# A change to a kernel

A Trainium2 kernel in raw Bass. Each change is traced through the code before it is run; then its result is given, and at the end why.

## The inputs

From the reference program:

~~~python
D_MODEL = 1024
BATCH = 1
SEQ = 512
DEPTH = 2
CHUNK = 64
N_MIXERS = 2
RET_HEADS = 4
RET_DK = D_MODEL // RET_HEADS
RET_DV = 2 * RET_DK
RET_QK = RET_HEADS * RET_DK
RET_VW = RET_HEADS * RET_DV
ROPE_BASE = 10000.0
ATT_HEADS = 16
ATT_DH = D_MODEL // ATT_HEADS
PAST_CHUNKS = 8
BAND_PAST = PAST_CHUNKS * CHUNK
BAND = (PAST_CHUNKS + 1) * CHUNK
MAX_REL = 256
REL_TABLE = MAX_REL + CHUNK
D_FF = 4 * D_MODEL
EPS = 1e-6
DEPTH_2 = 1
HEAD_DIM = 64
A_HEADS = 4
B_HEADS = 4
C_HEADS = 8
C_KV_HEADS = 2
A_W = A_HEADS * HEAD_DIM
B_W = B_HEADS * HEAD_DIM
C_QW = C_HEADS * HEAD_DIM
C_KVW = C_KV_HEADS * HEAD_DIM
N_BRANCH = 3
IN_SIZES = (A_W, A_W, A_W, B_W, B_W, B_W, B_HEADS, C_QW, C_KVW, C_KVW, D_MODEL, D_MODEL, D_MODEL)
IN_COLS = sum(IN_SIZES)
MOBA_BLOCK = 256
MOBA_TOPK = 3
Q_BLOCK = 128
WINDOW = 128
NUM_BUCKETS = 32
MAX_DISTANCE = 4096
D_FF_2 = 2816
CONV_WIDTH = 3
NEG = -1e30
SCALE = HEAD_DIM ** -0.5
_drawn_inputs = setup_inputs
def setup_inputs(seed=0):
    out = dict(first_inputs(seed))
    for name, value in second_inputs(seed + 1).items():
        if name != "x":
            out[name + "_2"] = value
    return out
def setup_inputs(seed=0):
    import zlib
    import numpy as np
    out = dict(_drawn_inputs(seed))
    spreads = {}
    factors = {'ret_gn_g': 4.621,
     'att_rel_bias': 23.024,
     'b_f_2': 22.136,
     'sinks_2': 7.701,
     'conv_b_2': 4.025,
     'mlp_norm_g': 4.037,
     'ln1_2': 3.106,
     'ln2_2': 3.851}
    for name, (base, spread) in spreads.items():
        noise = np.random.default_rng([zlib.crc32(name.encode()), seed]).standard_normal(out[name].shape)
        drawn = base * np.exp(spread * noise) if base else spread * noise
        out[name] = __import__('jax').numpy.asarray(drawn.astype(out[name].dtype))
    for name, factor in factors.items():
        out[name] = (out[name] * factor).astype(out[name].dtype)
    return out
~~~

## The kernel

This version passes the check below. Parts that the changes do not touch are left out, as marked.

~~~python
from contextlib import ExitStack
import numpy as np
import concourse.bass as bass
from concourse import mybir
F32 = mybir.dt.float32
F32R = mybir.dt.float32r
ALU = mybir.AluOpType
ACT = mybir.ActivationFunctionType
P = 128
S = 512
D = 1024
KT = D // P
# ... lines 13 to 16 left out
UNIT = 1024
RING = 4
LEAD = 3
RH, RK, RV, CH = 4, 256, 512, 64
# ... lines 21 to 23 left out
HEAD, WINDOW = 64, 128
FF2 = 2816
PAIRS = FF2 // P
GROUPS = [6, 6, 6, 4]
SCALE = HEAD ** -0.5
NORMS, BOTH = 7, 4
PAD = 240
STRIP = 640
C_MIX0, C_MLP0, C_MIX1, C_MLP1, C_FIN, C_LN1, C_LN2, C_LNF = [8 * n for n in range(8)]
C_BOTH = -1
# ... lines 34 to 37 left out
U_RET = 12 + 3 * 16 + 4
U_MLP = 64
U_ATT = 2 + 8 + 14 + 8
# ... lines 41 to 44 left out
HALF = S // 2
N_UNITS = U_RET + U_MLP + U_ATT + U_MLP + U_HEADS + U_MERGE + U_WO + U_GLU
P_AT, P_W = [0, 128, 384, 768], [128, 256, 384, 512]
T_AT, T_W = [0, 512, 896, 1152], [512, 384, 256, 128]
CP_AT, CP_W = [0, 128, 384, 640], [128, 256, 256, 256]
# ... lines 50 to 55 left out
QK_HI_OF = [6, 6, 6, 6, 6, 2, 2, 2]
QK_HI = [0, 6, 12, 18, 24, 30, 32, 34]
GATE_STEPS = {8: 0, 10: 1, 12: 2, 13: 3, 14: 4, 15: 5}
# ... lines 59 to 64 stand in the diff
        self.b, self.a, self.i = b, a, i
    def __add__(self, n):
        return Lin(self.b + n, self.a, self.i)
    def __sub__(self, n):
        return self + -n
    def __mul__(self, n):
        return Lin(self.b * n, self.a * n, self.i)
    def __floordiv__(self, n):
        assert self.a % n == 0
        return Lin(self.b // n, self.a // n, self.i)
    def __mod__(self, n):
        assert self.a % n == 0
        return self.b % n
    def val(self):
        if not self.a or self.i is None:
            return self.b
        x = self.i if self.a == 1 else self.i * self.a
        return x + self.b if self.b else x
    def fold(self, m):
        return Lin(self.b % m, self.a, self.i)
    def positive(self):
        return self.b > 0 or bool(self.a)
def lin(x):
    return x if isinstance(x, Lin) else Lin(x)
# ... lines 89 to 96 left out
        for (of, count), c in zip(waits, counts):
# ... lines 98 to 101 left out
class Place:
    def __init__(self):
        self.u, self.pe, self.t = Lin(0), Lin(0), Lin(0)
    def enter(self, i, du, dpe, dt):
        self.start = [self.u.b, self.pe.b, self.t.b]
        self.per = [du, dpe, dt]
        self.u, self.pe, self.t = (Lin(b, a, i) for b, a in zip(self.start, self.per))
# ... lines 109 to 112 left out
    def step(self, pe=1, t=1):
        self.u, self.pe, self.t = self.u + 1, self.pe + pe, self.t + t
def wait(eng, sem, count):
    count = lin(count)
    assert count.b > 0 or not count.a, count.b
    if count.positive():
        eng.wait_ge(sem, count.val())
def build(nc, stream, x_t, cols, wf, f_bias, sinks, rel_pad, rel_2, c_rope, c_decay, c_sq, c_tri, c_sel,
# ... lines 121 to 123 left out
    with ExitStack() as ctx:
        def sb(name, shape, dt=F32):
            return ctx.enter_context(nc.sbuf_tensor(name, shape, dt))
        def sem(name):
            return ctx.enter_context(nc.semaphore(name))
        raw = sb("raw", [P, RING, UNIT])
# ... lines 130 to 134 left out
        arena = sb("arena", [P, 17 * S])
# ... lines 136 to 143 left out
        w_hi = sb("w_hi", [P, RING, UNIT], F32R)
        w_lo = sb("w_lo", [P, RING, UNIT], F32R)
        x_hi = sb("x_hi", [P, KT, S], F32R)
        x_lo = sb("x_lo", [P, KT, S], F32R)
        arena_r = sb("arena_r", [P, 29 * S], F32R)
        colv = sb("colv", [P, N_COLS])
        small = sb("small", [P, 12, 16])
        banks = [ctx.enter_context(nc.psum_tensor(f"bank{n}", [P, S], F32)) for n in range(8)]
        def f_at(tile, n=1):
            return arena[:, tile * S:(tile + n) * S]
        def r_at(tile, n=1):
            return arena_r[:, tile * S:(tile + n) * S]
        def f32(ap):
            return ap.bitcast(F32)
# ... lines 158 to 163 left out
        sums = [small[:, 5, 4 * n:4 * n + 4] for n in range(2)]
# ... lines 165 to 187 left out
        raw_landed = [sem(f"raw_landed{n}") for n in range(RING)]
        hi_ready = sem("hi_ready")
        lo_ready = sem("lo_ready")
        products_done = sem("products_done")
# ... lines 192 to 232 left out
        y_scaled = sem("y_scaled")
        y_ready = sem("y_ready")
# ... lines 235 to 242 stand in the diff
                self.scores = sem(f"{n}_scores")
                self.biased = sem(f"{n}_biased")
# ... lines 245 to 307 left out
        rv_h = [r_at(8 + n) for n in range(4)]
        rv_l = [r_at(12 + n) for n in range(4)]
        rp_h, rp_l = arena_r[:, 16 * S:16 * S + 1280], arena_r[:, 16 * S + 1280:16 * S + 2560]
        ry_h = [r_at(21 + n) for n in range(4)]
        ry_l = [r_at(25 + n) for n in range(4)]
        y_home = lambda last: (rqk_h, rqk_l) if last else (ry_h, ry_l)
        onehot_sb = arena[0:BUCKETS + 2, 8 * S:8 * S + STRIP]
        strip_sb = arena[0:12, 10 * S:10 * S + STRIP]
# ... lines 316 to 323 stand in the diff
        vf = arena[:, 9 * S:17 * S].rearrange("p (a t d) -> p a t d", a=8, t=TT)
        of = [f_at(9 + n) for n in range(KT)]
        sq2 = [f_at(9 + n) for n in range(4)]
        acc2 = f_at(13)
        def pair_tile(pair, a=0, b=P):
            if not pair.a:
                return arena[a:b, (9 + pair.b) * S:(10 + pair.b) * S]
            return arena[a:b, bass.ds((pair * S + 9 * S).val(), S)]
# ... lines 332 to 364 left out
        def _(sp):
# ... lines 366 to 381 left out
            for th in range(2):
                for m in range(KT // 2):
                    wait(sp, out_ready, KT * th + 2 * m + 2)
                    rows = out[2 * m * P:(2 * m + 2) * P, th * HALF:(th + 1) * HALF]
# ... lines 386 to 389 left out
        def _(pe):
            at = Place()
            def mm3(dst, left, right, start, stop, check=True):
                (lh, ll), (rh, rl) = left, right
                kw = {} if check else {"skip_group_check": True}
                pe.matmul(dst, lh, rh, start=start, stop=False, **kw)
                pe.matmul(dst, lh, rl, start=False, stop=False, **kw)
                return pe.matmul(dst, ll, rh, start=False, stop=stop, **kw)
# ... lines 398 to 401 left out
            def proj(src=xs, n=KT, first=None, hooks={}, bank=None):
                slot = at.u % RING
                wait(pe, lo_ready, at.u + 1)
                rotating = bank is None
                if rotating:
                    bank = banks[at.t % 2]
                    wait(pe, tile_read, at.t - 1)
                for k in range(n):
                    if k in hooks:
                        hooks[k]()
                    if first:
                        for s, base in first:
                            wait(pe, s, lin(base) + (k + 1))
                    m = mm3(bank[:, :], w_at(slot, k * P, k * P + P), src(k), k == 0, k == n - 1)
                m.then_inc(products_done, 1)
                at.step(1, 1 if rotating else 0)
            def token_major(kk, hooks={}, banks_read=None, tiles=None):
                slot = at.u % RING
# ... lines 420 to 461 left out
            def two_tiles(src, first=None, hook=None):
                slot = at.u % RING
# ... lines 464 to 531 left out
            with pe.Fori(0, RH - 2) as i:
                at.enter(i, 16, 20, 16)
                ret_head(Lin(1, 1, i), False)
                at.leave(RH - 2)
# ... lines 536 to 559 stand in the diff
                    places = [(2, 0), (2, 128), (3, 0), (3, 256)]
                else:
                    places = [(2, 0), (4, 0), (2, 128), (3, 0)]
# ... lines 563 to 574 left out
            def turn(sm, hd, par, kind):
# ... lines 576 to 578 left out
                for j in (0, 1, 3, 2):
# ... lines 580 to 582 left out
                    for t in range(j, min(j + 2, TT) if window else TT):
                        k0 = 0 if not window else (t + 1) * P - CP_W[t]
                        src = (CP_AT if window else P_AT)[t] + j * P - k0
# ... lines 586 to 634 left out
            with pe.Fori(0, 2) as i:
                at.enter(i, 4, 4, 4)
                for j in range(4):
                    att_step(Lin(5 + j, 4, i), j % 2)
                at.leave(2)
            for s in range(13, 17):
# ... lines 641 to 647 stand in the diff
            proj(first=[(xl_ready, 40)], hooks={7: lambda: mean_square(BOTH)})
            proj(hooks={4: lambda: spread_rms(BOTH)})
            for kk in range(4):
                token_major(kk, {0: spread_first} if kk == 1 else {})
            proj()
            pe.wait_ge(wf_l, 1)
            for k in range(KT):
                m = mm3(banks[2][0:4, :], (wf_hi[:, k, :], wf_lo[:, k, :]), (x_hi[:, k, :], x_lo[:, k, :]),
# ... lines 656 to 713 left out
            def branches(c):
                slot = at.u % RING
# ... lines 716 to 765 left out
            def mean_half(th):
                bank, cols = banks[2 - 2 * th], (2 * th, 2 * th + 1)
# ... lines 768 to 781 left out
            for th in range(2):
                a, b = th * HALF, (th + 1) * HALF
                for j in range(KT):
                    n = KT * th + j
                    if th == 0:
                        wait(pe, lo_ready, u0 + j // 2 + 1)
# ... lines 788 to 799 left out
                    m.then_inc(products_done, 1)
# ... lines 801 to 805 left out
        @block.scalar
        def _(act):
# ... lines 808 to 814 stand in the diff
                u = at.u + ahead
# ... lines 816 to 822 stand in the diff
            def hi_of(j, gain, ready, count):
                wait(act, ready, count)
                act.activation(x_hi[:, j, :], h[:, j, :], ACT.Copy, scale=gain_of(gain, j)).then_inc(xh_ready, 1)
            def hi_and_square(q, n, j, gain, ready, count):
                hi_of(j, gain, ready, count)
                if j >= 4:
                    wait(act, acc_sum, 6 * n + max(1, j - 4))
                act.activation(sq[:, j % 4, :], h[:, j, :], ACT.Square).then_inc(sq_ready, 1)
                if n == BOTH:
                    if j >= 4:
                        wait(act, sum2, max(1, j - 4))
                    act.activation(sq2[j % 4], h[:, j, :], ACT.Square, scale=col(C_FIN + j)).then_inc(sq2_ready, 1)
            def square_only(n, j, ready, count):
                wait(act, ready, count)
# ... lines 837 to 943 left out
            def last_tiles(q, n, gain, per_unit, final=False):
                for j in range(KT):
                    if j % per_unit == 0:
                        split()
                        at.u = at.u + 1
                    at.pe, at.t = at.pe + 1, at.t + 1
                    if final:
                        square_only(n, j, tile_read, at.t)
# ... lines 952 to 976 stand in the diff
                    done += len(part)
                    hold(act, (sm.biased, hd * 4 + done), *([(sm.negmax, hd - 7)] if window else []))
                    for t in part:
                        a, w = (CP_AT[t], CP_W[t]) if window else (P_AT[t], P_W[t])
                        act.activation(pf[par][:, a:a + w], pf[par][:, a:a + w], ACT.Exp, bias=nm[par][:, t:t + 1],
                                       scale=-1.0, accum_out=sums[par][:, t:t + 1]).then_inc(sm.exp, 1)
            def turned_his(sm, hd, window=False):
                wait(act, sm.turned, hd + 1)
                places = TURNED_WINDOW if window else TURNED
                for j, (b, o) in enumerate(places):
                    a, w = (CT_AT[j], CT_W[j]) if window else (T_AT[j], T_W[j])
                    act.activation(pt_h[:, a:a + w], banks[b][:, o:o + w], ACT.Copy).then_inc(sm.turned_hi, 1)
            def q_hi(sm, half):
                a = HEAD * half
                act.activation(q_st[half][a:a + HEAD, :], af[0][a:a + HEAD, :], ACT.Copy).then_inc(sm.qk_hi, 1)
            def k_hi(sm, half):
                a = HEAD * half
                for b in (HEAD - a, a):
                    act.activation(kh_st[half][b:b + HEAD, :], af[1][a:a + HEAD, :], ACT.Copy).then_inc(sm.qk_hi, 1)
            def o_part(sm, dst, half):
                lo = HEAD * half
                act.activation(dst, banks[7][HEAD - lo:2 * HEAD - lo, :], ACT.Copy).then_inc(sm.o_part, 1)
            def out_hi(pair):
                hold(act, (att.o, pair * 2 + 2))
                act.activation(ao_h[pair.b] if not pair.a else arena_r[:, bass.ds((pair * S + 15 * S).val(), S)],
                               pair_tile(pair), ACT.Copy).then_inc(xh_ready, 1)
            def att_step(s, head_par, unit=False, late=True, early=True, pair=None, half=False, ended=None,
# ... lines 1004 to 1022 left out
                if late:
                    lo = HEAD * head_par
# ... lines 1025 to 1039 left out
            for c in range(2):
# ... lines 1041 to 1043 left out
                wait(act, products_done, at.pe)
# ... lines 1045 to 1052 left out
            with act.Fori(0, 2) as i:
                at.enter(i, 4, 4, 4)
# ... lines 1055 to 1058 left out
            for s in range(13, 17):
                att_step(Lin(s), (s + 1) % 2, early=s < 16, pair=Lin((s - 1) // 2), half=True,
# ... lines 1061 to 1069 stand in the diff
                split()
                at.step()
            wait(act, tile_read, at.t)
# ... lines 1073 to 1075 left out
            for kk in range(4):
                split()
                at.step(1, 0)
            wait(act, products_done, at.pe)
# ... lines 1080 to 1082 left out
            act.activation(wf_hi[:, :, :], wf_raw[:, :, :], ACT.Copy).then_inc(wf_h, 1)
# ... lines 1084 to 1086 left out
            act.activation(value_hi(hc), two_heads(banks[3][:, :]), ACT.Copy).then_inc(hyb_vh, 1)
            for s in range(-1, 17):
# ... lines 1089 to 1112 left out
                if s >= 1:
                    hd = s - 1
                    lo = HEAD * (hd % 2)
# ... lines 1116 to 1220 left out
        def _(dve):
# ... lines 1222 to 1224 left out
            def split(ahead=LEAD):
                if next_split_made[0]:
                    next_split_made[0] = False
                    return
                u = at.u + ahead
                if u.a == 0 and u.b >= N_UNITS:
                    return
                wait(dve, hi_ready, u + 1)
                s = u % RING
                dve.tensor_tensor(w_lo[:, s, :], raw[:, s, :], f32(w_hi[:, s, :]), ALU.subtract).then_inc(lo_ready, 1)
            def x_lo_of(q, j, gain):
                wait(dve, xh_ready, 8 * q + j + 1)
                g = gains_2[:, j:j + 1] if gain == C_BOTH else col(gain + j)
                dve.scalar_tensor_tensor(x_lo[:, j, :], h[:, j, :], g, f32(x_hi[:, j, :]),
                                         ALU.mult, ALU.subtract).then_inc(xl_ready, 1)
# ... lines 1240 to 1269 left out
            def add_tile(j):
                wait(dve, products_done, at.pe)
                dve.tensor_tensor(h[:, j, :], banks[(at.t - 1) % 2][:, :], h[:, j, :], ALU.add).then_inc(tile_read, 1)
# ... lines 1273 to 1303 left out
            def rotate(hd, x, part, between=None):
                wait(dve, products_done, at.pe)
                src = banks[(at.t - 1) % 2][:, :]
# ... lines 1307 to 1393 left out
            def last_tiles(q, gain, per_unit):
                if q is None:
                    for j in range(KT):
                        split()
                        at.step()
                        add_tile(j)
                    return
                for j in range(KT):
                    if j % per_unit == 0:
                        split()
                        at.u = at.u + 1
                    at.pe, at.t = at.pe + 1, at.t + 1
                    add_tile(j)
                    if j:
# ... lines 1408 to 1437 stand in the diff
                places = [(2, 0), (2, 128), (3, 0), (3, 256)] if window else [(2, 0), (4, 0), (2, 128), (3, 0)]
                for part in WHOLE if window else sm.parts:
                    for t in part:
# ... lines 1441 to 1444 left out
                        elif kind == "key":
# ... lines 1446 to 1448 left out
                        dve.tensor_tensor_reduce(pf[par][:, a:a + w], banks[b][:, o:o + w], bt, -1.0, HIGHEST,
                                                 ALU.add, ALU.min, nm[par][:, t:t + 1]).then_inc(sm.biased, 1)
# ... lines 1451 to 1454 left out
            def turned_los(sm, hd, window=False):
                places = TURNED_WINDOW if window else TURNED
                for j, (b, o) in enumerate(places):
                    a, w = (CT_AT[j], CT_W[j]) if window else (T_AT[j], T_W[j])
                    wait(dve, sm.turned_hi, hd * 4 + ((2, 2, 4, 4) if window else (1, 4, 4, 4))[j])
                    dve.tensor_tensor(pt_l[:, a:a + w], banks[b][:, o:o + w], f32(pt_h[:, a:a + w]),
                                      ALU.subtract).then_inc(sm.turned_lo, 1)
            def inverse(sm, hd, par):
                done = 0
                for part in sm.parts:
                    done += len(part)
                    t0, t1 = min(part), max(part) + 1
# ... lines 1467 to 1487 left out
            def o_sum(sm, dst, half):
                lo = HEAD * half
                dve.tensor_tensor(dst, banks[7][lo:lo + HEAD, :], dst, ALU.add).then_inc(sm.o, 1)
            def out_lo(pair):
                wait(dve, xh_ready, pair + (24 + 1))
                hi, lo = (ao_h[pair.b], ao_l[pair.b]) if not pair.a else (
                    arena_r[:, bass.ds((pair * S + n * S).val(), S)] for n in (15, 23))
                dve.tensor_tensor(lo, pair_tile(pair), f32(hi), ALU.subtract).then_inc(xl_ready, 1)
            def att_step(s, head_par, unit=False, late=True, early=True, pair=None, half=None, ended=None,
# ... lines 1497 to 1523 left out
                if late:
                    lo = HEAD * head_par
# ... lines 1526 to 1550 left out
            with dve.Fori(0, 2) as i:
                at.enter(i, 4, 4, 4)
# ... lines 1553 to 1555 left out
                at.leave(2)
            for s in range(13, 17):
                att_step(Lin(s), (s + 1) % 2, early=s < 16, pair=Lin((s - 1) // 2), half=s - 13,
# ... lines 1559 to 1566 stand in the diff
            make_diag(r_first).then_inc(first_diag, 1)
            first_pair(hyb, 1)
            for kk in range(4):
                split()
                at.step(1, 0)
                if kk == 1:
# ... lines 1573 to 1577 left out
            for t in range(TT):
                wait(dve, hyb_vh, t + 1)
                dve.scalar_tensor_tensor(value_lo(hv[t]), two_heads(banks[4 + t][:, :]), rcol[:, t:t + 1],
                                         f32(value_hi(hv[t])), ALU.mult, ALU.subtract).then_inc(hyb_vl, 1)
            dve.wait_ge(wf_h, 1)
            dve.tensor_tensor(wf_lo[:, :, :], wf_raw[:, :, :], f32(wf_hi[:, :, :]), ALU.subtract).then_inc(wf_l, 1)
# ... lines 1584 to 1593 left out
            for s in range(-1, 17):
# ... lines 1595 to 1634 left out
                if s >= 1:
                    lo = HEAD * ((s - 1) % 2)
# ... lines 1637 to 1649 left out
            def merged_lo(c):
                wait(dve, xh_ready, c + (48 + 1))
                if c.a:
                    hi, lo = (arena_r[:, bass.ds((c * S + n * S).val(), S)] for n in (16, 24))
                else:
                    hi, lo = mg_h[c.b], mg_l[c.b]
# ... lines 1656 to 1712 left out
            def product(pair):
                par = pair.b % 2
                wait(dve, silu_done, pair + 1)
                wait(dve, conv_2, pair * 2 + 2)
                dve.tensor_tensor(sf[par], cy[2 * par], cy[2 * par + 1], ALU.mult).then_inc(s_ready, 1)
# ... lines 1718 to 1798 left out
        def _(pool):
# ... lines 1800 to 1830 left out
            def y_los(hd, last=False):
                yh, yl = y_home(last)
                for c in range(4):
                    wait(pool, y_hi, hd * 4 + (c + 1))
                    pool.tensor_tensor(yl[c], oc[c], f32(yh[c]), ALU.subtract).then_inc(y_lo, 1)
            def ret_head(hd, first):
# ... lines 1837 to 1840 left out
                for n in range(4):
                    wait(pool, rope_hi, hd * 4 + (n + 1))
                    pool.tensor_tensor(rqk_l[n], qkf[n % 2], f32(rqk_h[n]), ALU.subtract).then_inc(rope_lo, 1)
# ... lines 1844 to 1848 left out
                for k, (src, ready) in enumerate(((oc, ret_o), ([sq[:, c, :] for c in range(4)], gn_sq))):
                    wait(pool, ready, hd * 4 + 2)
                    pool.tensor_tensor(acc[:, :], src[0], src[1], ALU.add).then_inc(gn_sum, 1)
                    for c in (2, 3):
                        wait(pool, ready, hd * 4 + (c + 1))
                        wait(pool, gn_sum, hd * 6 + (3 * k + c - 1))
                        pool.tensor_tensor(acc[:, :], acc[:, :], src[c], ALU.add).then_inc(gn_sum, 1)
            ret_head(Lin(0), True)
            with pool.Fori(0, RH - 1) as i:
                ret_head(Lin(1, 1, i), False)
# ... lines 1859 to 1867 stand in the diff
                for n, part in enumerate(WHOLE if window else sm.parts):
                    hold(pool, (sm.rinv, inverted + (n + 1)))
                    for t in part:
# ... lines 1871 to 1873 left out
            def toeplitz(sm, hd, table, row, offset, w):
                wait(pool, sm.biased, 4 * (hd - 1) if hd >= 2 else 0)
                src = bass.AP(table.tensor, row * P * STRIP + offset + P - 1, [[STRIP - 1, P], [1, w]])
                pool.dma_start(bias[hd % 2][:, 0:w], src).then_inc(sm.bias[hd % 2], 16)
            def mask_chunks(hd):
                last = bias[hd % 2][:, S - P:S]
                pool.wait_ge(att.bias[hd % 2], 16 * (hd // 2 + 1))
                pool.tensor_tensor(last, last, f32(sqr[:, 1, :]), ALU.add).then_inc(bias_masked, 1)
# ... lines 1882 to 1885 left out
            for hd in range(AH):
                if hd + 1 < AH:
                    mask_chunks(hd + 1)
                normalise(att, hd, hd % 2)
# ... lines 1890 to 1895 stand in the diff
            pool.dma_start(sel_sb, c_sel).then_inc(tri_landed, 16)
            pool.wait_ge(strip_spread, 16 * 12)
            def hyb_bias(hd):
                if hd < 4:
                    toeplitz(hyb, hd, strips, hd, 0, S)
                elif 8 <= hd < 16:
# ... lines 1902 to 1908 left out
            for th in range(2):
                a, b = th * HALF, (th + 1) * HALF
                for k in range(6):
# ... lines 1912 to 1914 left out
                    pool.tensor_tensor(acc[:, a:b], acc[:, a:b] if k else sq[:, 0, a:b], sq[:, (k + 1) % 4, a:b],
                                       ALU.add).then_inc(acc_sum, 1)
def rope_tables():
    half = RK // 2
# ... lines 1919 to 1921 left out
def decay_tables():
    m, n = np.arange(P)[:, None], np.arange(S)[None, :]
    seen = m // CH <= n // CH
# ... lines 1925 to 1931 left out
def bucket_table():
    f = np.float32
    ahead = 511 - np.arange(STRIP)
# ... lines 1935 to 1944 left out
def units(a):
    out = []
    def tile(w, at):
        u = features(w, slice(at, at + P), w.shape[0] // P)
        out.append(np.pad(u, ((0, 0), (0, UNIT - u.shape[1]))))
    def tokens(w, at, kks=range(4)):
        for kk in kks:
            out.append(w[kk * 256:(kk + 1) * 256, at:at + S].reshape(2, P, S).transpose(1, 0, 2).reshape(P, UNIT))
    def halves(w, cs=range(4)):
        for c in cs:
            part = w[:, c * 256:(c + 1) * 256].reshape(4, P, 2, P)
            out.append(part.transpose(1, 2, 0, 3).reshape(P, UNIT))
    def head_out(hd, cs=range(4)):
        halves(a["ret_w_out"][0][hd * RV:(hd + 1) * RV], cs)
    def mlp(n):
# ... lines 1960 to 1967 stand in the diff
            tokens(w, 2 * D, range(2))
        for at in (hd * RK, hd * RK + P, D + hd * RK, D + hd * RK + P):
            tile(w, at)
        tokens(w, 2 * D + hd * RV, range(0 if hd else 2, 4))
# ... lines 1972 to 2013 left out
    rows = np.concatenate([pair - qc for pair in pairs])
# ... lines 2015 to 2026 left out
    def down(g):
        done = sum(GROUPS[:g])
# ... lines 2029 to 2076 left out
~~~

## The check

Each version is built for the chip and then run in the instruction-level simulator with its race detector on. The run must end, and the outputs must be finite and agree with the reference within bounds. A version can fail by a data race, a semaphore race, a deadlock, NaN or inf, wrong values, a read of memory that it has not written, or a refusal by the build. The simulator fills memory that was never written with NaN and refuses most reads of bytes that still belong to an earlier tile.

## Change 1, to the kernel above

~~~diff
--- before.py
+++ after.py
@@ -59,6 +59,18 @@
 SINK_OF = [j + 4 * half for j in range(4) for half in range(2)]
 WHOLE, HALVES = [(0, 1, 2, 3)], [(3, 2), (1, 0)]
 PARTS = {"att": HALVES, "hyb": HALVES}
+QUARTER, BLOCK = S // 2, UNIT // 2
+B11, T1, B21, B22, T2, T3, T4 = range(7)
+def nth_a11(n):
+    return max(5 * n, 1)
+def nth_s1(n):
+    return 5 * n + 2
+def nth_a12(n):
+    return 5 * n + 3
+def nth_s2(n):
+    return 5 * n + 4
+def nth_s3(n):
+    return min(5 * n + 6, 20)
 BIAS_COUNT = [16, 16, 32, 32, None, None, None, None] + [48 + 16 * (n // 2) for n in range(8)]
 class Lin:
     def __init__(self, b, a=0, i=None):
@@ -235,8 +247,13 @@
         y_hi = sem("y_hi")
         y_lo = sem("y_lo")
         u_ready = sem("u_ready")
-        u_hi = sem("u_hi")
-        u_lo = sem("u_lo")
+        combo_sum = sem("combo_sum")
+        combo_hi = sem("combo_hi")
+        combo_lo = sem("combo_lo")
+        block_sum = sem("block_sum")
+        block_hi = sem("block_hi")
+        block_lo = sem("block_lo")
+        quarter_read = sem("quarter_read")
         class Heads:
             def __init__(self, n):
                 self.parts = PARTS[n]
@@ -316,8 +333,21 @@
         masks_sb = arena[:, 12 * S:12 * S + 3 * P].rearrange("p (m n) -> p m n", m=3)
         zf = [f_at(0), f_at(1)]
         uf = [f_at(2), f_at(3)]
-        uh = [r_at(n) for n in range(KT)]
-        ul = [r_at(8 + n) for n in range(KT)]
+        tf = arena[:, 4 * S:6 * S]
+        s1f, s2f, s4f = f_at(6), f_at(7), f_at(8)
+        wh_all, wl_all = (w[:, :, :].rearrange("p r n -> p (r n)") for w in (w_hi, w_lo))
+        def combo(kk, b, n=1):
+            a = (kk * 7 + b) * QUARTER
+            return (arena_r[:, o + a:o + a + n * QUARTER] for o in (0, 14 * S))
+        def combo_f(b, n=1):
+            if b in (B11, B21, B22):
+                return uf[b != B11][:, 0:n * QUARTER]
+            a = (b != T1) * (b - T2 + 1) * QUARTER
+            return tf[:, a:a + n * QUARTER]
+        def block_at(slot):
+            return wh_all[:, slot * BLOCK:(slot + 1) * BLOCK], wl_all[:, slot * BLOCK:(slot + 1) * BLOCK]
+        def weights(u, row, k):
+            return raw[:, (u + row) % RING, k * BLOCK:(k + 1) * BLOCK]
         pf = [arena[:, n * 1280:(n + 1) * 1280] for n in range(2)]
         af = [f_at(5), f_at(6)]
         bias = [f_at(7), f_at(8)]
@@ -536,24 +566,52 @@
             ret_head(Lin(RH - 1), False, True)
             for n in range(4):
                 ret_out(n, 4 * (RH - 1) if n == 0 else None, last=True)
-            def us(k):
-                return uh[k], ul[k]
-            def mlp(q, n, base):
+            def product(slot, b, bank, fresh, ready, read=None, combos=None):
+                (wh, wl), (of, count) = block_at(slot), ready
+                wait(pe, of, count)
+                if read is not None:
+                    wait(pe, quarter_read, read)
+                for kk in range(4):
+                    if combos is not None:
+                        wait(pe, combo_lo, combos + 5 * kk)
+                    a = kk * P
+                    m = mm3(banks[bank][:, 0:QUARTER], (wh[:, a:a + P], wl[:, a:a + P]), tuple(combo(kk, b)),
+                            fresh and kk == 0, kk == 3, False)
+                m.then_inc(products_done, 1)
+                at.pe = at.pe + 1
+            def down_seven(g):
+                u, made, rd = at.u, g * 20, g * 31
+                product(0, B11, 4, True, (block_lo, made + nth_a11(0)), combos=made + 1)
+                product(2, T1, 6, True, (block_lo, made + nth_s1(0)), combos=made + 2)
+                product(3, B21, 7, True, (block_lo, made + nth_a12(0)), combos=made + 3)
+                product(5, T2, 4, False, (block_lo, made + nth_s2(0)), rd + 1, combos=made + 4)
+                product(6, B22, 6, False, (lo_ready, u + 1), rd + 2)
+                for n in range(1, 4):
+                    x, x_old, seen = 4 + n % 2, 5 - n % 2, rd + (7 * n - 2)
+                    product(0, B11, x, True, (block_lo, made + nth_a11(n)), seen - 2 if n > 1 else None)
+                    if n == 1:
+                        wait(pe, combo_lo, made + 20)
+                    product(1, T3, x_old, False, (block_lo, made + nth_s3(n - 1)), seen - 1)
+                    product(2, T1, 6, True, (block_lo, made + nth_s1(n)), seen)
+                    product(3, B21, 7, True, (block_lo, made + nth_a12(n)))
+                    product(4, T4, x_old, False, (lo_ready, u + 2 * n), seen + 2)
+                    product(5, T2, x, False, (block_lo, made + nth_s2(n)))
+                    product(6, B22, 6, False, (lo_ready, u + (2 * n + 1)), seen + 3)
+                product(7, T3, 4, True, (block_lo, made + nth_s3(3)), rd + 24)
+                product(4, T4, 7, True, (lo_ready, u + 8))
+                at.u = at.u + 8
+            def mlp(q, n, g):
                 proj(first=[(xl_ready, 8 * q)], hooks={7: lambda: mean_square(n)})
                 proj(hooks={4: lambda: spread_rms(n)})
                 for _ in range(6):
                     proj()
                 with pe.Fori(0, 3) as i:
-                    at.enter(i, 16, 16, 16)
-                    proj(us, first=[(u_lo, Lin(base, 8, i))])
-                    for _ in range(7):
-                        proj(us)
+                    at.enter(i, 16, 36, 8)
+                    down_seven(Lin(g, 1, i))
                     for _ in range(8):
                         proj()
                     at.leave(3)
-                proj(us, first=[(u_lo, base + 24)])
-                for _ in range(7):
-                    proj(us)
+                down_seven(Lin(g + 3))
             mlp(1, 1, 0)
             def scores(sm, hd, half, kind):
                 if kind == "window":
@@ -641,7 +699,7 @@
                 att_step(Lin(s), (s + 1) % 2, unit=False, early=s < 15, half=s - 13)
             for n in range(4):
                 two_tiles(lambda k: attended(4 + k), (xl_ready, 28) if n == 0 else None)
-            mlp(4, 3, 32)
+            mlp(4, 3, 4)
             def spread_first():
                 wait(pe, first_diag, 1)
                 pe.matmul(banks[3][:, :], ones[:, :], diag[:, :, :], start=True, stop=True).then_inc(first_spread, 1)
@@ -808,7 +866,7 @@
             hold = holder(xh_ready)
             at = Place()
             next_split_made = [False]
-            def split(ahead=LEAD):
+            def split(ahead=LEAD, freed=None):
                 if next_split_made[0]:
                     next_split_made[0] = False
                     return
@@ -816,7 +874,7 @@
                 if u.a == 0 and u.b >= N_UNITS:
                     return
                 wait(act, raw_landed[u % RING], (u // RING + 1) * 16)
-                wait(act, products_done, at.pe)
+                wait(act, products_done, at.pe if freed is None else freed)
                 act.activation(w_hi[:, u % RING, :], raw[:, u % RING, :], ACT.Copy).then_inc(hi_ready, 1)
             def gain_of(gain, j):
                 return gains_2[:, j:j + 1] if gain == C_BOTH else col(gain + j)
@@ -952,25 +1010,82 @@
                     else:
                         hi_and_square(q, n, j, gain, tile_read, at.t)
             last_tiles(1, 1, C_MLP0, 2)
-            def mlp_up(base):
+            def combo_his(kk, b, n, of, count):
+                hi, _ = combo(kk, b, n)
+                wait(act, of, count)
+                act.activation(hi, combo_f(b, n), ACT.Copy).then_inc(combo_hi, 1)
+            def block_his(slot, src, freed, of, count, done=block_hi):
+                wait(act, of, count)
+                wait(act, products_done, freed)
+                act.activation(block_at(slot)[0], src, ACT.Copy).then_inc(done, 1)
+            def landed(u):
+                return raw_landed[u % RING], (u // RING + 1) * 16
+            def mlp_up(g):
+                u, sums = at.u + 8, g * 16
                 for j in range(KT):
-                    split()
+                    kk = j // 2
+                    if j < 5:
+                        split()
+                    elif j == 5:
+                        block_his(0, weights(u, 0, 0), at.pe, *landed(u))
+                    elif j == 6:
+                        block_his(2, s1f, at.pe, block_sum, sums + 1)
+                        block_his(3, weights(u, 0, 1), at.pe, *landed(u))
+                    else:
+                        block_his(5, s2f, at.pe, block_sum, sums + 2)
                     at.step()
-                    wait(act, u_ready, lin(base) + (j + 1))
-                    act.activation(uh[j], uf[j % 2], ACT.Copy).then_inc(u_hi, 1)
-            def mlp(n, base):
+                    if j % 2 == 0:
+                        if kk:
+                            combo_his(kk - 1, T3, 2, combo_sum, sums + 4 * kk)
+                        combo_his(kk, B11, 1, u_ready, g * 8 + (j + 1))
+                    else:
+                        combo_his(kk, T1, 1, combo_sum, sums + (4 * kk + 1))
+                        combo_his(kk, B21, 2, u_ready, g * 8 + (j + 1))
+                        combo_his(kk, T2, 1, combo_sum, sums + (4 * kk + 2))
+            def down_seven(g, tile=lambda j, read: None):
+                u, p, sums, rd = at.u, at.pe, g * 16, g * 31
+                block_his(6, s4f, p, block_sum, sums + 4, hi_ready)
+                for n in range(1, 4):
+                    old = p + (7 * n - 9 if n > 1 else 0)
+                    at_1 = old if n > 1 else p - 1
+                    v = u + 2 * n
+                    block_his(0, weights(v, 0, 0), old + 1, *landed(v))
+                    block_his(1, weights(v - 2, 1, 0), at_1 + 2 if n > 1 else p, block_sum, sums + (4 * n - 1))
+                    if n == 1:
+                        combo_his(3, T3, 2, combo_sum, sums + 16)
+                    block_his(2, s1f, at_1 + 3, block_sum, sums + (4 * n + 1))
+                    block_his(3, weights(v, 0, 1), at_1 + 4, *landed(v))
+                    if n == 1:
+                        tile(0, rd + 5)
+                    block_his(4, weights(v - 2, 1, 1), at_1 + 5 if n > 1 else p, *landed(v - 1), hi_ready)
+                    block_his(5, s2f, at_1 + 6 if n > 1 else p + 4, block_sum, sums + (4 * n + 2))
+                    if n > 1:
+                        tile(2 * n - 2, rd + (7 * n - 2))
+                    block_his(6, s4f, at_1 + 7 if n > 1 else p + 5, block_sum, sums + (4 * n + 4), hi_ready)
+                    if n < 3:
+                        tile(2 * n - 1, rd + (7 * n + 3))
+                block_his(7, weights(u + 6, 1, 0), p, block_sum, sums + 15)
+                block_his(4, weights(u + 6, 1, 1), p + 24, *landed(u + 7), hi_ready)
+                tile(5, rd + 24)
+                at.u, at.pe = at.u + 8, at.pe + 28
+                split(0, p + 21)
+                tile(6, rd + 28)
+                split(1, p + 23)
+                tile(7, rd + 31)
+                split(2)
+            def mlp(n, g, tile):
                 root(n)
                 keep_rms(n)
-                mlp_up(base)
+                mlp_up(Lin(g))
                 with act.Fori(0, 3) as i:
-                    at.enter(i, 16, 16, 16)
-                    for j in range(KT):
-                        split()
-                        at.step()
-                    mlp_up(Lin(base + 8, 8, i))
+                    at.enter(i, 16, 36, 8)
+                    down_seven(Lin(g, 1, i))
+                    mlp_up(Lin(g + 1, 1, i))
                     at.leave(3)
-            mlp(1, 0)
-            last_tiles(2, 2, C_MIX1, 1)
+                down_seven(Lin(g + 3), tile)
+            def last_tile(q, n, gain):
+                return lambda j, read: hi_and_square(q, n, j, gain, quarter_read, read)
+            mlp(1, 0, last_tile(2, 2, C_MIX1))
             def exps(sm, hd, par, window=False):
                 done = 0
                 for part in WHOLE if window else sm.parts:
@@ -1061,9 +1176,8 @@
                          ended=Lin(s - 9) if s < 16 else None, sets=s == 13)
             out_hi(Lin(7))
             last_tiles(4, 3, C_MLP1, 2)
-            mlp(3, 32)
             act.wait_ge(gains_made, 1)
-            last_tiles(5, BOTH, C_BOTH, 1)
+            mlp(3, 4, last_tile(5, BOTH, C_BOTH))
             root(BOTH)
             keep_rms(BOTH)
             for _ in range(2):
@@ -1408,30 +1522,124 @@
                         x_lo_of(q, j - 1, gain)
                 x_lo_of(q, KT - 1, gain)
             last_tiles(1, C_MLP0, 2)
-            def mlp_up(base):
+            def combo_los(g, kk, b, n, nth):
+                hi, lo = combo(kk, b, n)
+                wait(dve, combo_hi, g * 20 + (5 * kk + nth))
+                dve.tensor_tensor(lo, combo_f(b, n), f32(hi), ALU.subtract).then_inc(combo_lo, 1)
+            def block_los(slot, src, of, count, done=block_lo):
+                hi, lo = block_at(slot)
+                wait(dve, of, count)
+                dve.tensor_tensor(lo, src, f32(hi), ALU.subtract).then_inc(done, 1)
+            def mlp_up(g):
+                u, made = at.u + 8, g * 20
                 for j in range(KT):
-                    split()
+                    kk = j // 2
+                    if j < 5:
+                        split()
+                    elif j == 5:
+                        block_los(0, weights(u, 0, 0), block_hi, made + nth_a11(0))
+                    elif j == 6:
+                        block_los(2, s1f, block_hi, made + nth_s1(0))
+                        block_los(3, weights(u, 0, 1), block_hi, made + nth_a12(0))
+                    else:
+                        block_los(5, s2f, block_hi, made + nth_s2(0))
                     at.step()
                     scaled(zf[j % 2]).then_inc(tile_read, 1)
                     wait(dve, tile_read, at.t)
+                    wait(dve, combo_sum, g * 16 + (4 * kk - 1 + j % 2))
                     dve.scalar_tensor_tensor(uf[j % 2], zf[j % 2], 0.0, zf[j % 2], ALU.max, ALU.mult)\
                         .then_inc(u_ready, 1)
-                    wait(dve, u_hi, lin(base) + (j + 1))
-                    dve.tensor_tensor(ul[j], uf[j % 2], f32(uh[j]), ALU.subtract).then_inc(u_lo, 1)
-            def mlp(n, base):
+                    if j % 2 == 0:
+                        if kk:
+                            combo_los(g, kk - 1, T3, 2, 5)
+                        combo_los(g, kk, B11, 1, 1)
+                    else:
+                        combo_los(g, kk, T1, 1, 2)
+                        combo_los(g, kk, B21, 2, 3)
+                        combo_los(g, kk, T2, 1, 4)
+            def down_seven(g, tile=lambda j: None):
+                u, p, made, rd = at.u, at.pe, g * 20, g * 31
+                def add(bank, j, half, done, behind=None):
+                    wait(dve, products_done, p + done)
+                    if behind is not None:
+                        wait(dve, quarter_read, rd + behind)
+                    part = h[:, j, half * QUARTER:(half + 1) * QUARTER]
+                    dve.tensor_tensor(part, banks[bank][:, 0:QUARTER], part, ALU.add).then_inc(quarter_read, 1)
+                def a11(n):
+                    block_los(0, weights(u + 2 * n, 0, 0), block_hi, made + nth_a11(n))
+                def s1(n):
+                    block_los(2, s1f, block_hi, made + nth_s1(n))
+                def a12(n):
+                    block_los(3, weights(u + 2 * n, 0, 1), block_hi, made + nth_a12(n))
+                def s2(n):
+                    block_los(5, s2f, block_hi, made + nth_s2(n))
+                def s3(n, slot=1):
+                    block_los(slot, weights(u + 2 * n, 1, 0), block_hi, made + nth_s3(n))
+                def s4(n):
+                    block_los(6, s4f, hi_ready, u + (2 * n + 1), lo_ready)
+                def a22(n):
+                    block_los(4, weights(u + 2 * n, 1, 1), hi_ready, u + (2 * n + 2), lo_ready)
+                s4(0)
+                add(4, 0, 0, 1)
+                a11(1)
+                add(6, 1, 1, 2)
+                s3(0)
+                add(7, 0, 0, 3, 1)
+                combo_los(g, 3, T3, 2, 5)
+                s1(1)
+                add(4, 0, 1, 4)
+                a12(1)
+                add(6, 0, 1, 5, 4)
+                for n in range(1, 4):
+                    x, x_old, j, k, seen = 4 + n % 2, 5 - n % 2, 2 * n, 7 * n - 2, 7 * n - 2
+                    a22(n - 1)
+                    add(x, j, 0, k + 1)
+                    s2(n)
+                    add(x_old, j - 1, 1, k + 2, seen - 4 if n > 1 else 2)
+                    tile(2 * n - 2)
+                    s4(n)
+                    add(6, j + 1, 1, k + 3)
+                    if n < 3:
+                        a11(n + 1)
+                    else:
+                        s3(3, 7)
+                    add(7, j, 0, k + 4, seen + 1)
+                    if n < 3:
+                        s3(n)
+                    add(x_old, j - 1, 0, k + 5)
+                    if n < 3:
+                        s1(n + 1)
+                    else:
+                        a22(3)
+                    add(x, j, 1, k + 6)
+                    if n < 3:
+                        tile(2 * n - 1)
+                        a12(n + 1)
+                        add(6, j, 1, k + 7, seen + 6)
+                add(5, 7, 0, 25)
+                add(5, 7, 1, 25, 22)
+                at.u, at.pe = at.u + 8, at.pe + 28
+                split(0)
+                add(6, 6, 1, 26, 25)
+                tile(5)
+                add(4, 7, 1, 27, 27)
+                add(4, 7, 0, 27, 26)
+                tile(6)
+                split(1)
+                add(7, 7, 0, 28, 30)
+                split(2)
+                tile(7)
+            def mlp(n, g, tile):
                 rms(n)
                 dve.wait_ge(rbc_ready, n + 1)
-                mlp_up(base)
+                mlp_up(Lin(g))
                 with dve.Fori(0, 3) as i:
-                    at.enter(i, 16, 16, 16)
-                    for j in range(KT):
-                        split()
-                        at.step()
-                        add_tile(j)
-                    mlp_up(Lin(base + 8, 8, i))
+                    at.enter(i, 16, 36, 8)
+                    down_seven(Lin(g, 1, i))
+                    mlp_up(Lin(g + 1, 1, i))
                     at.leave(3)
-            mlp(1, 0)
-            last_tiles(2, C_MIX1, 1)
+                down_seven(Lin(g + 3), tile)
+            mlp(1, 0, lambda j: x_lo_of(2, j, C_MIX1))
             def maxima(sm, hd, par, n_bias, kind, sink=None):
                 hold(dve, (sm.scores, hd + 1), *([n_bias] if n_bias is not None else []))
                 window = kind == "window"
@@ -1559,8 +1767,7 @@
                          ended=Lin(s - 9) if s < 16 else None, sets=s == 13)
             out_lo(Lin(7))
             last_tiles(4, C_MLP1, 2)
-            mlp(3, 32)
-            last_tiles(5, C_BOTH, 1)
+            mlp(3, 4, lambda j: x_lo_of(5, j, C_BOTH))
             rms(BOTH)
             dve.wait_ge(rbc_ready, BOTH + 1)
             dve.wait_ge(r_first_ready, 1)
@@ -1859,9 +2066,52 @@
             y_los(Lin(RH - 1), True)
             sum_squares(1)
             pool.wait_ge(strip_saved, 16)
-            for n in range(12):
-                wait(pool, lo_ready, U_RET + 4 + 4 * n)
+            def combos(g, kk):
+                made, done = 16 * g + 4 * kk, 20 * g + 5 * kk
+                even, odd = uf
+                t1, t2, t3, t4 = (combo_f(t) for t in (T1, T2, T3, T4))
+                wait(pool, u_ready, 8 * g + 2 * kk + 1)
+                wait(pool, combo_lo, done - 3)
+                pool.tensor_tensor(t1, even[:, QUARTER:S], even[:, 0:QUARTER], ALU.subtract).then_inc(combo_sum, 1)
+                wait(pool, u_ready, 8 * g + 2 * kk + 2)
+                wait(pool, combo_lo, done - 1)
+                wait(pool, combo_sum, made + 1)
+                pool.tensor_tensor(t2, odd[:, QUARTER:S], t1, ALU.subtract).then_inc(combo_sum, 1)
+                wait(pool, combo_lo, done)
+                pool.tensor_tensor(t3, odd[:, QUARTER:S], even[:, QUARTER:S], ALU.subtract).then_inc(combo_sum, 1)
+                wait(pool, combo_sum, made + 2)
+                pool.tensor_tensor(t4, odd[:, 0:QUARTER], t2, ALU.subtract).then_inc(combo_sum, 1)
+            def block_sums(g, n, u):
+                made, done = 16 * g + 4 * n, 20 * g
+                wait(pool, raw_landed[(u + 1) % RING], ((u + 1) // RING + 1) * 16)
+                if n:
+                    wait(pool, block_lo, done + nth_s1(n - 1))
+                pool.tensor_tensor(s1f, weights(u, 1, 0), weights(u, 1, 1), ALU.add).then_inc(block_sum, 1)
+                wait(pool, raw_landed[u % RING], (u // RING + 1) * 16)
+                wait(pool, block_sum, made + 1)
+                if n:
+                    wait(pool, block_lo, done + nth_s2(n - 1))
+                pool.tensor_tensor(s2f, s1f, weights(u, 0, 0), ALU.subtract).then_inc(block_sum, 1)
+                pool.tensor_tensor(weights(u, 1, 0), weights(u, 0, 0), weights(u, 1, 0), ALU.subtract)\
+                    .then_inc(block_sum, 1)
+                wait(pool, block_sum, made + 2)
+                if n:
+                    wait(pool, lo_ready, u - 1)
+                pool.tensor_tensor(s4f, weights(u, 0, 1), s2f, ALU.subtract).then_inc(block_sum, 1)
+            def mlp(g0, first_unit, between=lambda n: None):
+                for g in range(4):
+                    u = first_unit + 16 * g + 8
+                    combos(g0 + g, 0)
+                    combos(g0 + g, 1)
+                    block_sums(g0 + g, 0, u)
+                    combos(g0 + g, 2)
+                    combos(g0 + g, 3)
+                    for n in range(1, 4):
+                        block_sums(g0 + g, n, u + 2 * n)
+                        between(3 * g + n - 1)
+            def spread_strip(n):
                 pool.dma_start(strips[n], strip_once[n:n + 1, :].broadcast_to([P, STRIP])).then_inc(strip_spread, 16)
+            mlp(0, U_RET, spread_strip)
             sum_squares(2)
             def normalise(sm, hd, par, window=False):
                 inverted = 8 * len(sm.parts) + hd - 8 if window else hd * len(sm.parts)
@@ -1890,6 +2140,7 @@
                 if hd + 2 < AH:
                     toeplitz(att, hd + 2, rel_pad, hd + 2, 0, S)
             sum_squares(3)
+            mlp(4, U_RET + U_MLP + U_ATT)
             sum_both()
             pool.wait_ge(xl_ready, 32)
             pool.dma_start(tri_sb, c_tri).then_inc(tri_landed, 16)
@@ -1960,8 +2211,9 @@
         for g in range(4):
             for c in range(8):
                 tile(a["mlp_w1"][n], g * D + c * P)
+            rows = a["mlp_w2"][n][g * D:(g + 1) * D].reshape(KT // 2, 2, P, D).swapaxes(0, 1).reshape(D, D)
             for c in range(8):
-                tile(a["mlp_w2"][n][g * D:(g + 1) * D], c * P)
+                tile(rows, c * P)
     w = a["ret_w_in"][0]
     for hd in range(RH):
         if not hd:
~~~

### Trace

1. The diff by hunk:
- Constants and the `nth_*` counts.
- Semaphores `combo_*`, `block_*` and `quarter_read` replace `u_hi` and `u_lo`.
- New views: `tf` (arena 4S:6S), `s1f`/`s2f`/`s4f` (tiles 6 to 8), `combo` (arena_r, 28S), and eight 512-wide blocks in `w_hi`/`w_lo`.
- PE: `product` and `down_seven` on banks 4 to 7.
- PE: the second `mlp` call passes 4.
- ACT: `split(freed)`, `combo_his`, `block_his`, `down_seven` with `tile`.
- DVE: the low parts and the quarter adds.
- Pool: `combos`, `block_sums`.
- Host: w2 rows reordered, even k tiles first.

2. Is the algebra right? S1=A21+A22, S2=S1-A11, S3=A11-A21, S4=A12-S2. T1=B12-B11, T2=B22-T1, T3=B22-B12, T4=B21-T2.
For n=0, bank 4 gives P1 to C11. After T2 is accumulated it goes to C12, after T3 to C22, and after T4 to C21. Bank 6 gives S1·T1 to C22, then with S4·B22 to C12. Bank 7 gives P2 to C11. These are the Winograd sums. The host reorder puts even k tiles in half 0, which matches `uf[0]` for even tiles. Closed.

3. Do the views fit? The last combo starts at (3*7+6)*256 = 6912 and ends at 7168 = 14S. The low copy ends at 28S, inside 29S. `tf` holds four quarters: T1 at 0, T2 at 256, T3 at 512, T4 at 768, so `combo_f(T3, 2)` covers T3 and T4. No SBUF tensor grows. `onehot_sb` overlaps `s4f`, but Pool waits on `strip_saved` before its sums. The Pool operands are all SBUF, which is legal for that engine.

4. Are negative counts legal? `combo_sum` at g=0, j=0 is -1 with a=0, so the assertion passes and no wait is emitted. In the loop, g=Lin(1,1,i) gives b=15. Closed.

5. Are block slots reused safely? Products per group are 1 to 5 for n=0, 6 to 12 for n=1, 13 to 19 for n=2, 20 to 26 for n=3, then 27 and 28. At n=2, `old` is p+5, so slot 0 waits for p+6, slot 1 for p+7, slot 2 for p+8 and slot 6 for p+12. Each is that slot's last product. Slot 4 at the end waits for p+24. `split(0, p+21)` and `split(1, p+23)` cover blocks 0-1 and 2-3. Loop totals are 28+8=36 products and 8 rotated tiles. Closed.

6. Are PSUM banks safe? Quarter adds count 1 to 5, 6 to 12, 13 to 19, 20 to 25, 26 to 31. PE at n=1 accumulates T3 into bank 4 after read 4 and restarts bank 6 after read 5. T4 comes after read 7 and B22 after read 8. At n=2, bank 4 restarts after read 10, which is its last read. The last bank-4 restart waits for 24. The `first_mm` clear covers the whole bank, and the Trainium skill's PSUM page says later matmuls accumulate where bits are set; each bank holds one open group. Closed.

7. Do Pool overwrites race? T1 waits for `combo_lo` 5kk-3, T2 for 5kk-1, T3 for 5kk. `uf` even waits for `combo_sum` 4kk-1 and odd for 4kk. S1 waits for the earlier S1 low, S2 likewise, and S4 for `lo_ready` u-1. S3 is written in place after `made + 1` orders S1's read. Closed.

8. Do the `block_hi` numbers match ACT's order? A11(0), S1(0), A12(0), S2(0) are 1 to 4. In ACT's n=1 pass, A11(1)=5, S3(0)=6, S1(1)=7, A12(1)=8, S2(1)=9. Blocks 4 and 6 increment `hi_ready` instead. A11(2) is number 10 and is issued as the first block of ACT's n=2 pass. `nth_a11(2)` is 10, which agrees.

9. Can the engines advance when `tile` is None, as in the Fori? DVE at n=1 runs `a22(0)`, add 6, `s2(1)`, add 7, `s4(1)`, add 8, then `a11(2)`. ACT needs only product p+6 and the landed weight for A11(2). Product 6 is issued with its operands ready. This passes.

10. Does the last `down_seven(Lin(g + 3), tile)` advance too? Here `tile` on ACT calls `hi_and_square(..., quarter_read, read)`, and `hi_of` begins with `wait(act, ready, count)`. For g=3, rd is 93.
- `tile(0, rd + 5)` needs 98. DVE's five n=0 adds come before anything that needs ACT's later work. It passes.
- At the end of ACT's n=1 pass, `tile(2 * n - 1, rd + (7 * n + 3))` is `tile(1, rd + 10)`, needing 103.

11. Where does DVE reach 103? Its n=1 adds are (x, j, 0)=99, (x_old, j-1, 1)=100 and (6, j+1, 1)=101. Then `if n < 3: a11(n + 1)` emits `block_los(0, ..., block_hi, made + nth_a11(2))`, a wait for made+10. Only afterwards come add(7)=102 and add(x_old, j-1, 0)=103.

12. Can `block_hi` reach made+10 otherwise? By step 8, ACT has issued nine of this group. The tenth, `block_his(0, weights(v, 0, 0), ...)` of n=2, follows `tile(1, rd + 10)` in ACT's stream. No other engine increments `block_hi`. ACT waits for 103 while `quarter_read` is 101, and DVE waits for A11(2), which is behind ACT's wait. The two streams are in order, so neither passes.

13. Is the ACT wait count perhaps just too large? The tenth add writes C21 of tile 1, so that tile really is unfinished before it. The cycle is real and independent of timing.

14. Weighing: bank, slot and Pool orders close, and no build refusal appears. The first mlp's final group should stop with ACT at `quarter_read` 103 and DVE at `block_hi` made+10, on every schedule. The forecast is a deadlock.

Verdict before the run: it deadlocks (chance of passing: 4 in 100).

### Result

The version deadlocked.

~~~text
DeadlockException: Deadlock detected!
simulate(): machine quiescent with 8 timeline(s) still parked — deadlock:
  Core 0: DVE waits for ACT, ACT waits for DVE.
  The program has branches, so an instruction said to be still to come may never run.
  Core 0: DVE is stuck at I-12964 (TensorTensor, kernel.py:1532): block_hi (Sem177) is 69 and must be >= 70. ACT I-9625 (Activation, kernel.py:1020) would add 1, but comes 3 instructions after I-9621, where ACT is stuck; 50 more instructions would add to it.
  Core 0: ACT is stuck at I-9621 (Activation, kernel.py:883): quarter_read (Sem179) is 101 and must be >= 103. DVE I-12967 (TensorTensor, kernel.py:1567) would add 1, but comes 2 instructions after I-12964, where DVE is stuck; 84 more instructions would add to it.
  Core 0: PL is stuck at I-16491 (EventSemaphore, just before kernel.py:2089): raw_landed3 (Sem123) is 496 and must be >= 512. SP I-112 (DMACopy, kernel.py:408) adds 16 on each pass of its loop, and SP is stuck in that loop at I-17257.
  Core 0: PE is stuck at I-2892 (EventSemaphore, just before kernel.py:425): block_lo (Sem178) is 69 and must be >= 70. DVE I-12964 (TensorTensor, kernel.py:1532) would add 1, but DVE is stuck at it; 50 more instructions would add to it.
  Core 0: SP is stuck at I-17257 (FusedRegOps, just before kernel.py:408): lo_ready (Sem125) is 123 and must be >= 124. DVE I-12984 (TensorTensor, kernel.py:1532) would add 1, but comes 11 instructions after I-12964, where DVE is stuck; 162 m
~~~

## Trying a fix

Steps 11 and 12 found it: `quarter_read` 101 below 103, `block_hi` 69 below 70. The pass n=2 repeats the slip: `tile(3, rd + 17)` precedes A11(3). A repair must put A11 and S3 of the next pass ahead of each such tile; DVE's order stays.

~~~diff
--- before.py
+++ after.py
@@ -1058,4 +1058,6 @@
                     if n == 1:
                         tile(0, rd + 5)
+                    else:
+                        tile(2 * n - 3, rd + (7 * n - 4))
                     block_his(4, weights(v - 2, 1, 1), at_1 + 5 if n > 1 else p, *landed(v - 1), hi_ready)
                     block_his(5, s2f, at_1 + 6 if n > 1 else p + 4, block_sum, sums + (4 * n + 2))
@@ -1063,6 +1065,4 @@
                         tile(2 * n - 2, rd + (7 * n - 2))
                     block_his(6, s4f, at_1 + 7 if n > 1 else p + 5, block_sum, sums + (4 * n + 4), hi_ready)
-                    if n < 3:
-                        tile(2 * n - 1, rd + (7 * n + 3))
                 block_his(7, weights(u + 6, 1, 0), p, block_sum, sums + 15)
                 block_his(4, weights(u + 6, 1, 1), p + 24, *landed(u + 7), hi_ready)
~~~

Tiles 1 and 3 now follow A12 of passes 2 and 3, with counts rd+10 and rd+17 unchanged. DVE needs only A11, S3 and S1 from ACT before its own low part of the tile, and all three precede it. The order of `block_hi`, `hi_ready` and `xh_ready` increments is unchanged. Tile 4 still waits for Pool's sums, which need only earlier work. The main risk is a race or wrong value hidden behind the deadlock, or a left-out count in the second `mlp`. Chance of passing: 77 in 100.

The patched version passed the check.

The run confirms that the final groups of both `mlp` calls now finish with correct values; the patched version was not run on a chip. The patch cures the fault. It gives up some early issue: tiles 1 and 3 also sit behind S1 and A12, which DVE does not need before adds 10 and 17. "A repair must put A11 and S3" is too strong: DVE's `a11(n + 1)` and `s3(n)` could instead move behind the add (not run). The sentence that Pool's sums for tile 4 need only earlier work rests on the left-out body of `sum_squares`; the passing run shows that the wait is met.

## Why change 1 failed

The rule is that an engine's unmet wait blocks its later instructions. The Trainium skill's PSUM page states strict FIFO queues for ScalarE and VectorE. Before the change, `last_tiles` ran `split()` and then the tile on both engines, so ACT issued each high part before a tile wait that DVE's add had to meet. A chip would hang too, since the same counters gate the same in-order streams (not run).

The trace in hindsight. The trace's forecast was right, and steps 10 to 12 decided it. Step 3's claim that `strip_saved` frees the `onehot_sb` bytes rests on left-out lines. The first result already bore out step 9, since the groups in the Fori had advanced and the build had accepted the kernel. It could not test the last group's later reads; the patched version ran them, with the sums and bank order of steps 2 and 6 unchanged, and passed the check.

To carry over. When work with its own wait is threaded into one engine's stream, in every group or only in the last, count what the other engines must receive from that stream before the awaited value can be reached, and check that each such item is issued ahead of the wait.
